# A change to a kernel

A Trainium2 kernel in Tile. Each change is traced through the code before it is run; then its result is given, and at the end why.

## The inputs

From the reference program:

~~~python
D_MODEL = 1024
BATCH = 1
SEQ = 512
DEPTH = 2
DEC_BATCH = 8
DEC_SEQ = 8
PAST_LEN = 4096
PAGE_SIZE = 128
N_META = 16
N_MIXERS = 2
N_LAYERS_A = (DEPTH + 1) // 2
N_LAYERS_B = DEPTH // 2
S5_WIDTH = D_MODEL
S5_GROUP = 16
S5_GROUPS = S5_WIDTH // S5_GROUP
S5_STATE = 64
RG_WIDTH = D_MODEL
RG_BLOCKS = 4
RG_BLOCK = RG_WIDTH // RG_BLOCKS
RG_CONV = 4
RG_C = 8.0
FF_WIDTH = 2816
FF_CONV = 3
DN_ALPHA = (2 * DEPTH) ** 0.25
DN_BETA = (8 * DEPTH) ** -0.25
LN_EPS = 1e-5
kernel_name = "s5_rglru_convffn_deepnorm_meta_step"
~~~

The reference program's inputs, by name, type and shape:

~~~text
x_prompt: float32 [1, 512, 1024]
x_sample: float32 [8, 8, 1024]
state_s5_re: float32 [1, 8, 64, 64]
state_s5_im: float32 [1, 8, 64, 64]
state_rg_h: float32 [1, 8, 1024]
state_rg_conv: float32 [1, 8, 3, 1024]
state_ffn_conv: float32 [2, 8, 2, 5632]
meta_tokens: float32 [16, 1024]
s5_w_in: float32 [1, 1024, 1024]
s5_lam_re: float32 [1, 64, 64]
s5_lam_im: float32 [1, 64, 64]
s5_log_step: float32 [1, 64]
s5_b_re: float32 [1, 64, 64, 16]
s5_b_im: float32 [1, 64, 64, 16]
s5_c_re: float32 [1, 64, 16, 64]
s5_c_im: float32 [1, 64, 16, 64]
s5_d: float32 [1, 1024]
s5_w_out: float32 [1, 1024, 2048]
rg_w_in: float32 [1, 1024, 2048]
rg_conv_w: float32 [1, 4, 1024]
rg_conv_b: float32 [1, 1024]
rg_w_gates: float32 [1, 4, 256, 512]
rg_b_gates: float32 [1, 2048]
rg_lam: float32 [1, 1024]
rg_w_out: float32 [1, 1024, 1024]
ffn_w_up: float32 [2, 1024, 5632]
ffn_conv_w: float32 [2, 3, 5632]
ffn_conv_b: float32 [2, 5632]
ffn_w_down: float32 [2, 2816, 1024]
ln_g: float32 [2, 2, 1024]
ln_b: float32 [2, 2, 1024]
~~~

## The kernel

This version passes the check below. Parts that the changes do not touch are left out, as marked.

~~~python
import math
from contextlib import ExitStack
import concourse.bass as bass
import concourse.tile as tile
from concourse import mybir
from concourse.masks import make_identity
F32 = mybir.dt.float32
F32R = mybir.dt.float32r
I32 = mybir.dt.int32
AF = mybir.ActivationFunctionType
ALU = mybir.AluOpType
P = 128
NT = 592
TP = 528
HALF = 296
C0 = 216
DM = 8
FT = 22
NP = 32
CH = 8
NK = 74
KP = 66
ALPHA = 4.0 ** 0.25
EPS = 1e-5
MAGIC = 1.5 * 2.0 ** 23
GROUPS = ((0, 8), (8, 15), (15, 22))
AHEAD = (8, 15)
NQ = 4
NG = 2 * NQ
SHARED = (2, 5, 7)
CENTER = 4
# ... lines 32 to 34 left out
SM_COLS = dict(fcw=(0, 264), fcb=(264, 352), rcw=(352, 384), rcb=(384, 392), bg=(392, 408), lam=(408, 416),
               lng=(416, 448), lnb=(448, 480), h0=(480, 544), rhist=(544, 736))
SM_N = 736
def ffn_keys(l):
    keys = []
    up = lambda q: [("up", l, q), ("up", l, q + FT)]
    done = 0
    for g, (k0, k1) in enumerate(GROUPS):
        while done < min(k1 + 1, FT):
            keys += up(done)
            done += 1
        keys += [("down", l, g, m) for m in range(DM)]
    return keys
def rg_keys():
    x = lambda n: [("rgin", DM + 2 * n), ("rgin", DM + 2 * n + 1)] if n < 4 else []
    gate = lambda n: [("rgin", 2 * n), ("rgin", 2 * n + 1)] if n < 4 else []
    keys = x(0) + x(1) + gate(0) + [("rgg", 0)]
    for n in range(1, 4):
        keys += x(n + 1) + [("rgg", n)] + gate(n)
    return keys + [("rgout", m) for m in range(DM)]
def trunk(tc, x, xn, s5p, s5bc, smp, fhist, w5i, w5o, wri, wrg, wro, wup, wdn, o_y, o_s5, o_rgh, o_rgc, o_ffc):
    nc = tc.nc
    V, G, A, T = nc.vector, nc.gpsimd, nc.scalar, nc.tensor
    with ExitStack() as ctx:
        cst = ctx.enter_context(tc.tile_pool(name="cst", bufs=1))
        wp = ctx.enter_context(tc.tile_pool(name="wp", bufs=1))
        hlp = ctx.enter_context(tc.tile_pool(name="hlp", bufs=1))
        rp = ctx.enter_context(tc.tile_pool(name="rp", bufs=1))
        RES = [rp.tile([P, NT], F32, name=f"res{m}") for m in range(DM)]
        pp = ctx.enter_context(tc.tile_pool(name="pp", bufs=1, space=bass.MemoryType.PSUM))
        order = [0, 1, 2, 3]
        def psum(i=None):
            i = order[0] if i is None else i
            order.remove(i)
            order.append(i)
            return pp.tile([P, 1024], F32, tag=f"mm{i}", name="mm")
# ... lines 71 to 91 left out
        at = {"load": 0, "hi": 0, "conv": 0, "get": 0}
        def load(to):
            while at["load"] < min(to, len(keys)):
                src, kk = source(keys[at["load"]])
                t = wp.tile([P, 8, P], F32, tag="wraw", name="wraw", bufs=3)
                nc.sync.dma_start(t[:, 0:kk, :], src)
                raw[at["load"]] = (t, kk)
                at["load"] += 1
        def convert_hi(to):
            while at["hi"] < min(to, len(keys)):
                t, kk = raw[at["hi"]]
                hi = wp.tile([P, 8, P], F32R, tag="whi", name="whi", bufs=4)
                A.activation(hi[:, 0:kk, :], t[:, 0:kk, :], AF.Copy)
                ready[at["hi"]] = [hi, None]
                at["hi"] += 1
        def convert_lo(to, eng=V):
            while at["conv"] < min(to, len(keys)):
                t, kk = raw.pop(at["conv"])
                hi = ready[at["conv"]][0]
                lo = wp.tile([P, 8, P], F32R, tag="wlo", name="wlo", bufs=4)
                eng.tensor_tensor(lo[:, 0:kk, :], t[:, 0:kk, :], hi[:, 0:kk, :].bitcast(F32), op=ALU.subtract)
                ready[at["conv"]][1] = lo
                at["conv"] += 1
        def pump(load_to, conv_to, eng=V):
            load(load_to)
            while at["conv"] < min(conv_to, len(keys)):
                convert_hi(at["conv"] + 1)
                convert_lo(at["conv"] + 1, eng)
        def weights(key, ahead=True, eng=V):
            i = at["get"]
            assert keys[i] == key, (keys[i], key)
            at["get"] += 1
            if ahead:
                pump(i + 5, i + 3, eng)
            return ready.pop(i)
        def mm3(out, w, k, xh, xl, start, stop):
            hi, lo = w
            T.matmul(out, hi[:, k, :], xh, start=start, stop=False)
            T.matmul(out, hi[:, k, :], xl, start=False, stop=False)
            T.matmul(out, lo[:, k, :], xh, start=False, stop=stop)
        def part(ps, w, srcs, cols, k0=0, k1=None, first=True, last=True, wk=0):
            k1 = len(srcs) if k1 is None else k1
            into(ps[:, C0 + cols[0]:C0 + cols[1]], w, srcs, cols, k0, k1, first, last, wk)
        def into(out, w, srcs, cols, k0, k1, first, last, wk=0):
            c0, c1 = cols
            for k in range(k0, k1):
                xh, xl = srcs[k]
                mm3(out, w, wk + k, xh[:, c0:c1], xl[:, c0:c1], first and k == k0, last and k == k1 - 1)
        def split(src, hi, lo, scols=slice(0, NT)):
            A.activation(hi[:, scols], src[:, scols], AF.Copy)
            V.tensor_tensor(lo[:, scols], src[:, scols], hi[:, scols].bitcast(F32), op=ALU.subtract)
        ident = cst.tile([P, P], F32, name="ident")
        make_identity(nc, ident)
        ones = cst.tile([P, P], F32, name="ones")
        V.memset(ones, 1.0 / 1024.0)
        sm = cst.tile([P, SM_N], F32, name="sm")
# ... lines 148 to 155 left out
        def hlpair():
            return (hlp.tile([P, NT], F32R, tag="hl", name="hi", bufs=16),
                    hlp.tile([P, NT], F32R, tag="hl", name="lo", bufs=16))
        def expm1_steps(pool, src, shape, name, both=True):
            def t(tag, dt=F32):
                return pool.tile(shape, dt, tag=f"ex_{tag}_{shape[1]}", name=f"{name}_{tag}")
# ... lines 162 to 180 left out
            ex = pool.tile(shape, F32, name=f"{name}_ex")
# ... lines 182 to 189 left out
            res = pool.tile(shape, F32, name=f"{name}_em1")
# ... lines 191 to 193 left out
        def expm1(*args):
            g = expm1_steps(*args)
            while True:
                try:
                    next(g)
                except StopIteration as end:
                    return end.value
        FULL = ((0, HALF), (HALF, NT))
        HX = [hlpair() for _ in range(DM)]
        GY, GL, GW = [None] * DM, {}, {}
        def glu_part(m, h, k1, ahead=True):
            if m not in GW:
                GW[m] = (weights(("s5out", m), ahead), weights(("s5out", m + DM), ahead))
            ps, k0 = GL.pop((m, h), None) or (psum(), 0)
            c0, c1 = FULL[h]
            for i, w in enumerate(GW[m]):
                for k in range(k0, k1):
                    mm3(ps[:, 512 * i:512 * i + HALF], w, k, GY[k][0][:, c0:c1], GY[k][1][:, c0:c1], k == 0, k == DM - 1)
            GL[m, h] = ps, k1
        with ExitStack() as c5:
            dp = c5.enter_context(tc.tile_pool(name="dp", bufs=1, space=bass.MemoryType.DRAM))
            s5 = c5.enter_context(tc.tile_pool(name="s5", bufs=1))
            sp0 = s5.tile([P, S5_N0], F32, name="sp0")
            nc.sync.dma_start(sp0, s5p[:, 0:S5_N0])
            sp1 = s5.tile([P, 2, NP, 8], F32, name="sp1")
            bB = s5.tile([P, DM, 2, NQ * 16], F32, name="bB")
            col = lambda n: sp0[:, S5_COLS[n][0]:S5_COLS[n][1]]
            lre, lim, ls, dsk = col("lre"), col("lim"), col("ls"), col("dsk")
            sb = s5.tile([P, 2 * CH - 1, 16], F32, name="lagsb")
            G.memset(sb[:, 0:CH - 1, :], 0.0)
            diag = s5.tile([P, 16], F32, name="diag")
# ... lines 225 to 227 left out
            bsts = [s5.tile([P, 2, NQ, 32], F32, name=f"bst{b}") for b in range(2)]
            for t in bsts:
                G.memset(t, 0.0)
            sel_a, sel_b = (s5.tile([P, NQ, 16, CH], F32, name=f"sel{n}") for n in range(2))
# ... lines 232 to 239 left out
            apr, api, nai = (s5.tile([P, NP, CH + 1], F32, name=f"ap{n}") for n in range(3))
            G.memset(apr[:, :, 0:1], 1.0)
            G.memset(api[:, :, 0:1], 0.0)
            def wide():
                return s5.tile([P, 2, HALF], F32, tag="t", name="t", bufs=4)
            stage = [RES[k] if k < 4 else wide().rearrange("p a t -> p (a t)") for k in range(DM)]
            def split_x(k, h):
                c = slice(HALF * h, HALF * h + HALF)
                nc.sync.dma_start(stage[k][:, c], x[k, :, c])
                A.activation(HX[k][0][:, c], stage[k][:, c], AF.Copy)
                V.tensor_tensor(HX[k][1][:, c], stage[k][:, c], HX[k][0][:, c].bitcast(F32), op=ALU.subtract)
            S = [P, NP]
            cnt = [0]
            def small(shape=None, dt=F32):
                cnt[0] += 1
                if shape is not None:
                    return s5.tile(shape, dt, name=f"pv{cnt[0]}")
                n, slots = cnt[0], NT // NP
                v = RES[DM - 1 - n // slots][:, NP * (n % slots):NP * (n % slots) + NP]
                return v if dt == F32 else v.bitcast(dt)
            ph8, qr, qi, m8 = small(S, I32), small(S), small(S), small(S)
            quarter = small([P, 1], I32)
            V.memset(quarter, 1 << 30)
            tc_ = small([P, NP, CH // 2])
            def tt(a, b, op, out):
                V.tensor_tensor(out, a, b, op=op)
# ... lines 266 to 285 left out
                    yield V.scalar_tensor_tensor(sn, sn, (-1.0) ** ((d - 1) // 2) / math.factorial(d), z,
                                                 op0=ALU.add, op1=ALU.mult)
                yield V.scalar_tensor_tensor(sn, sn, 1.0, hh, op0=ALU.add, op1=ALU.mult)
                yield V.tensor_scalar(cs, z, 1.0 / math.factorial(12), None, op0=ALU.mult)
                for d in (10, 8, 6, 4, 2):
                    yield V.scalar_tensor_tensor(cs, cs, (-1.0) ** (d // 2) / math.factorial(d), z,
                                                 op0=ALU.add, op1=ALU.mult)
                yield V.tensor_scalar(cs, cs, 1.0, None, op0=ALU.add)
                omc, sth, cth = small(), small(), small()
                yield V.scalar_tensor_tensor(omc, sn, 2.0, sn, op0=ALU.mult, op1=ALU.mult)
                yield V.scalar_tensor_tensor(sth, sn, 2.0, cs, op0=ALU.mult, op1=ALU.mult)
                yield V.tensor_scalar(cth, omc, -1.0, 1.0, op0=ALU.mult, op1=ALU.add)
                em1, mag = yield from expm1_steps(s5, rl, S, "mag")
                nr, ni = small(), small()
                yield tt(em1, cth, ALU.mult, nr)
                yield tt(mag, sth, ALU.mult, ni)
                yield tt(nr, omc, ALU.subtract, nr)
                yield V.tensor_scalar(apr[:, :, 1], nr, 1.0, None, op0=ALU.add)
                yield V.tensor_copy(api[:, :, 1], ni)
                def cmul(a, n, o0):
                    shape = [P, NP, n]
                    ar, ai = (v[:, :, a:a + 1].to_broadcast(shape) for v in (apr, api))
                    xr, xi = (v[:, :, 1:1 + n] for v in (apr, api))
                    outr, outi = (v[:, :, o0:o0 + n] for v in (apr, api))
                    t = tc_[:, :, 0:n]
                    yield tt(ai, xi, ALU.mult, t)
                    yield tt(ar, xr, ALU.mult, outr)
                    yield tt(outr, t, ALU.subtract, outr)
                    yield tt(ai, xr, ALU.mult, t)
                    yield tt(ar, xi, ALU.mult, outi)
                    yield tt(outi, t, ALU.add, outi)
                yield from cmul(1, 1, 2)
                yield from cmul(2, 2, 3)
                yield from cmul(4, 4, 5)
                for r_, t in enumerate((apr, api)):
                    A.activation(apw[:, :, r_], t[:, :, 0:CH].rearrange("p (q i) j -> p q i j", i=NQ), AF.Copy)
                ph1, ph2, ph4 = small(None, I32), small(None, I32), small(None, I32)
                yield V.tensor_scalar(ph1, r, 2.0 ** 31 / math.pi, 2147483520.0, op0=ALU.mult, op1=ALU.min)
                yield V.tensor_tensor(ph2, ph1, ph1, op=ALU.add)
                yield V.tensor_tensor(ph4, ph2, ph2, op=ALU.add)
                yield V.tensor_tensor(ph8, ph4, ph4, op=ALU.add)
                den, t0 = small(), small()
                yield tt(lre, lre, ALU.mult, den)
                yield tt(lim, lim, ALU.mult, t0)
                yield tt(den, t0, ALU.add, den)
                yield V.reciprocal(den, den)
                yield tt(nr, lre, ALU.mult, qr)
                yield tt(ni, lim, ALU.mult, t0)
                yield tt(qr, t0, ALU.add, qr)
                yield tt(qr, den, ALU.mult, qr)
                yield tt(ni, lre, ALU.mult, qi)
                yield tt(nr, lim, ALU.mult, t0)
                yield tt(qi, t0, ALU.subtract, qi)
                yield tt(qi, den, ALU.mult, qi)
                yield V.tensor_scalar(nai, api, -1.0, None, op0=ALU.mult)
                yield tt(mag, mag, ALU.mult, m8)
                yield tt(m8, m8, ALU.mult, m8)
                yield tt(m8, m8, ALU.mult, m8)
            bb = s5.tile([P, DM, 2, NQ, 16], F32, name="bb")
            bT = bB.rearrange("p q a c -> p q (a c)")
            aT = s5.tile([P, DM // 2, P], F32, name="aT")
            apw = RES[4][:, 0:512].rearrange("p (q r i j) -> p q r i j", q=DM, r=2, i=NQ)
            def bbar(a0, a1):
                n = a1 - a0
                shape = [P, n, NQ, 16]
                t = wide()
                t1, t2 = (t[:, i, 0:64 * n].rearrange("p (q i h) -> p q i h", q=n, h=16) for i in range(2))
                qv = [v[:, NQ * a0:NQ * a1].rearrange("p (q i) -> p q i", i=NQ)[:, :, :, None].to_broadcast(shape)
                      for v in (qr, qi)]
                br, bi = (bB[:, a0:a1, a].rearrange("p q (i h) -> p q i h", h=16) for a in range(2))
                for (a, b, op), r in zip(((br, bi, ALU.subtract), (bi, br, ALU.add)), range(2)):
                    V.tensor_tensor(t1, a, qv[0], op=ALU.mult)
                    V.tensor_tensor(t2, b, qv[1], op=ALU.mult)
                    V.tensor_tensor(bb[:, a0:a1, r], t1, t2, op=op)
            sm8 = s5.tile([P, 2, NP, 8], F32, name="sm8")
            m8b = m8[:, :, None].to_broadcast([P, NP, 8])
            hold = s5.tile([P, NP, 2, 9], F32, name="hold")
            sxt = [s5.tile([P, 2, NQ, NK + 1], F32, name=f"sx{b}") for b in range(2)]
            for t in sxt:
                G.memset(t[:, :, :, 0:1], 0.0)
            PD = []
            U, XW, CC, BST, VV, BT, TOE = {}, {}, {}, {}, {}, {}, {}
            UT, UD, GD, PJ, PH, D0, ST, FL = {}, {}, {}, {}, {}, {}, {}, {}
            def by_group(dram):
                return dram.rearrange("c t -> (c t)").rearrange("(g p k) -> p g k", g=NG, k=NK)
            def project(m, h):
                if h == 0:
                    UT[m] = (weights(("s5in", m), False), s5.tile([P, NT], F32, tag="ut", name="ut", bufs=2))
                w, ut = UT[m]
                c0, c1 = FULL[h]
                ps = psum((0, 3)[len(PD) % 2])[:, 0:HALF]
                PD.append(m)
                for k in range(DM):
                    mm3(ps, w, k, HX[k][0][:, c0:c1], HX[k][1][:, c0:c1], k == 0, k == DM - 1)
                PJ[m, h] = ps
            def projected(m, h):
                c0, c1 = FULL[h]
                A.activation(UT[m][1][:, c0:c1], PJ.pop((m, h)), AF.Copy)
                if h == 1:
                    UD[m] = dp.tile([P, NT], F32, name=f"ud{m}")
                    nc.scalar.dma_start(UD[m], UT[m][1])
            def fetch_u(q):
                U[q] = s5.tile([P, NG, NK], F32, tag="u", name="u", bufs=3)
                nc.sync.dma_start(U[q], by_group(UD.pop(q)))
            def phases(a):
                n2 = 2 * NQ
                ph = s5.tile([P, NK, n2], I32, tag="ph", name="ph")
                V.tensor_copy(ph[:, 0, :], ph8[:, n2 * a:n2 * a + n2])
                n = 1
                while n < KP:
                    w = min(n, KP - n)
                    V.tensor_tensor(ph[:, n:n + w, :], ph[:, 0:w, :], ph[:, n - 1:n, :].to_broadcast([P, w, n2]),
                                    op=ALU.add)
                    n += w
                V.tensor_copy(ph[:, KP:NK, :], ph[:, 0:1, :].to_broadcast([P, NK - KP, n2]))
                pc = s5.tile([P, NK, n2], I32, tag="t", name="pc", bufs=4)
                V.tensor_tensor(pc.rearrange("p k q -> p (k q)"), ph.rearrange("p k q -> p (k q)"),
                                quarter.to_broadcast([P, NK * n2]), op=ALU.add)
                PH[a] = ph, pc
            def tables(a):
                for t, c in zip(PH.pop(a), (HALF, 0)):
                    for i in range(2):
                        A.activation(RES[2 * a + i][:, c:c + HALF].rearrange("p (q k) -> p q k", q=NQ),
                                     t[:, :, NQ * i:NQ * i + NQ].rearrange("p k i -> p i k"), AF.Sin,
                                     scale=2 * math.pi / 2.0 ** 32)
            def fetch_c(q):
                CC[q] = s5.tile([P, 256], F32, tag="bc", name="bc", bufs=2)
                nc.sync.dma_start(CC[q], s5bc[q, :, 128:384])
            def assemble(q):
                cc = CC[q].rearrange("p (a i g h) -> p a i g h", a=2, g=2, h=16)
                c = s5.tile([P, 2, NQ, 16], F32, tag="cq", name="cq", bufs=2)
                bst = bsts[q % 2]
                for g in range(2):
                    rows = slice(64 * g, 64 * g + 64)
                    A.activation(c[rows, 0], cc[rows, g, :, g, :], AF.Copy)
                    A.activation(c[rows, 1], cc[rows, 1 - g, :, g, :], AF.Copy, scale=-1.0)
                    for r in range(2):
                        A.activation(bst[rows, r, :, 16 * g:16 * g + 16], bb[rows, q, r], AF.Copy)
                CC[q] = c
            def turn(dst, srcs):
                pt = psum(2)
                for n, s_ in enumerate(srcs):
                    T.transpose(pt[:, n * P:(n + 1) * P], s_, ident)
                n = len(srcs)
                A.activation(dst, pt[:, 0:n * P].rearrange("p (n s) -> p n s", n=n), AF.Copy)
            def turn_b(a0, a1):
                turn(bT[:, a0:a1], [bb[:, q].rearrange("p r i h -> p (r i h)") for q in range(a0, a1)])
            def flip_b(q):
                BT[q] = s5.tile([P, 3, NQ * P], F32, tag="bt", name="bt")
                pt = psum(0 if q > 1 else 1).rearrange("p (r c) -> p r c", r=2)
                for i in range(NQ):
                    for r in range(2):
                        rows = slice(64 * r, 64 * r + 64)
                        T.matmul(pt[:, r, i * P:(i + 1) * P], sel_b[rows, i].rearrange("p h j -> p (h j)"),
                                 bT[rows, q, :], start=True, stop=True)
                FL[q] = pt
            def flipped(q):
                pt = FL.pop(q)
                A.activation(BT[q][:, 0:2], pt, AF.Copy)
                A.activation(BT[q][:, 2], pt[:, 1], AF.Copy, scale=-1.0)
            def spread(q):
                XW[q] = pt = psum(2).rearrange("p (r c) -> p r c", r=2)
                for i in range(NQ):
                    for r in range(2):
                        rows = slice(32 * (q % 2 * 2 + r), 32 * (q % 2 * 2 + r) + 32)
                        T.matmul(pt[:, r, i * P:(i + 1) * P], sel_a[rows, i].rearrange("p h j -> p (h j)"),
                                 aT[rows, q // 2, :], start=True, stop=True)
            def operators(q):
                b3, pt = BT.pop(q), XW[q]
                XW[q] = s5.tile([P, 2, 2, NQ * P], F32, tag="xw", name="xw")
                for r, part in enumerate((b3[:, 0:2], b3[:, 0:3:2])):
                    V.tensor_tensor(XW[q][:, r], part, pt[:, r:r + 1, :].to_broadcast([P, 2, NQ * P]), op=ALU.mult)
            def carries(q):
                c = CC[q]
                VV[q] = v = s5.tile([P, 4, NQ, CH, 16], F32, tag="v", name="v", bufs=2)
                sh = [P, NQ, CH, 16]
                for m, (a, b) in enumerate(((0, apr), (1, api), (0, nai), (1, apr))):
                    G.tensor_tensor(v[:, m], c[:, a, :, None, :].to_broadcast(sh),
                                    b[:, NQ * q:NQ * q + NQ, 1:CH + 1, None].to_broadcast(sh), op=ALU.mult)
            def lags(q):
                v, c, bst = VV[q], CC.pop(q), bsts[q % 2]
                pl = psum(0 if q < DM - 1 else 2)
                for n in range(2):
                    for i in range(NQ):
                        T.matmul(pl[32 * i:32 * i + 32, 0:16], bst[:, n, i, :], c[:, n, i, :], start=n == 0, stop=n == 1)
                for n in range(4):
                    for i in range(NQ):
                        T.matmul(pl[32 * i:32 * i + 32, 16:P], bst[:, n // 2, i, :],
                                 v[:, n, i, 0:CH - 1, :].rearrange("p d h -> p (d h)"), start=n == 0, stop=n == 3)
                BST[q] = pl
            def windows(q):
                pl = BST.pop(q)
                A.activation(sb[:, CH:2 * CH - 1, :].rearrange("p d h -> p (d h)"), pl[:, 16:P], AF.Copy)
                V.scalar_tensor_tensor(sb[:, CH - 1, :], diag, dsk[:, q:q + 1], pl[:, 0:16],
                                       op0=ALU.mult, op1=ALU.add)
                TOE[q] = dp.tile([NG, P, P], F32, name=f"td{q}")
                src = bass.AP(tensor=sb.tensor, offset=sb.offset, ap=[sb.ap[0], [16, CH], [1, P]])
                nc.sync.dma_start(TOE[q].rearrange("g (h j) c -> (g h) j c", j=CH), src)
            def fetch_lags(q):
                lagged = s5.tile([P, NG, P], F32, tag="lagged", name="lagged", bufs=2)
                nc.sync.dma_start(lagged, TOE[q].rearrange("g p c -> p g c"))
                TOE[q] = lagged
            def decays(q):
                d0 = s5.tile([P, NQ, NK], F32, tag="d0", name="d0")
                A.activation(d0, m8[:, NQ * q:NQ * q + NQ, None].to_broadcast([P, NQ, NK]), AF.Copy)
                G.memset(d0[:, :, 0:1], 0.0)
                G.memset(d0[:, :, KP:NK], 0.0)
                D0[q] = d0
            def states(q):
                u, x_ = U[q], XW.pop(q)
                pb, pt = [], psum(1)
                for n, terms in enumerate(((x_[:, 0, 0], x_[:, 1, 1]), (x_[:, 1, 0], x_[:, 0, 1]))):
                    ps = pt[:, 512 * n:512 * n + HALF]
                    for i in range(NQ):
                        for t, w in enumerate(terms):
                            for g in range(2):
                                T.matmul(ps[64 * g:64 * g + 64, NK * i:NK * i + NK],
                                         w[:, P * i + 64 * g:P * i + 64 * g + 64], u[:, 2 * i + g, :],
                                         start=t == 0, stop=t == 1)
                    pb.append(ps)
                ST[q] = pb
            both = [P, 2, HALF]
            def scans(q):
                cs_ = RES[q].rearrange("p (a t) -> p a t", a=2)
                a, b = (v[:, None, :].to_broadcast(both) for v in ST.pop(q))
                m1, m2 = wide(), wide()
                V.tensor_tensor(m1, a, cs_, op=ALU.mult)
                V.tensor_tensor(m2, b, cs_, op=ALU.mult)
                V.tensor_tensor(m1[:, 0], m1[:, 0], m2[:, 1], op=ALU.add)
                V.tensor_tensor(m1[:, 1], m2[:, 0], m1[:, 1], op=ALU.subtract)
                v = m1.rearrange("p a (q k) -> p a q k", q=NQ)[:, :, :, KP:NK]
                V.tensor_tensor(v, v, sm8[:, :, NQ * q:NQ * q + NQ, :], op=ALU.add)
                d0 = D0.pop(q).rearrange("p q k -> p (q k)")
                for r in range(2):
                    V.tensor_tensor_scan(m1[:, r], d0, m1[:, r], 0.0, ALU.mult, ALU.add)
                ST[q] = m1, m2
            def turned(q):
                cs_ = RES[q].rearrange("p (a t) -> p a t", a=2)
                m1, m2 = ST.pop(q)
                m3 = wide()
                V.tensor_tensor(m2, m1[:, 0:1].to_broadcast(both), cs_, op=ALU.mult)
                V.tensor_tensor(m3, m1[:, 1:2].to_broadcast(both), cs_, op=ALU.mult)
                sx = sxt[q % 2]
                quad = lambda t: t.rearrange("p (q k) -> p q k", q=NQ)
                V.tensor_tensor(sx[:, 0, :, 1:NK + 1], quad(m2[:, 0]), quad(m3[:, 1]), op=ALU.subtract)
                V.tensor_tensor(sx[:, 1, :, 1:NK + 1], quad(m2[:, 1]), quad(m3[:, 0]), op=ALU.add)
            def ends(q):
                sx, n = sxt[q % 2], slice(NQ * q, NQ * q + NQ)
                A.activation(hold[:, n].rearrange("p n r s -> p r n s"), sx[:, :, :, KP:NK + 1], AF.Copy)
                A.activation(sx[:, :, :, KP:NK], sp1[:, :, n, :], AF.Copy)
            def outputs(q):
                v, toe, u, sx = VV.pop(q), TOE.pop(q), U.pop(q), sxt[q % 2]
                gu = s5.tile([P, NG, NK], F32, tag="gu", name="gu", bufs=2)
                pt = psum(3)
                ps = [pt[:, 512 * g:512 * g + HALF] for g in range(2)]
                at_ = lambda g, i: ps[g][:, NK * i:NK * i + NK]
                for i in range(NQ):
# ... lines 543 to 554 left out
                GD[q] = dp.tile([P, NT], F32, name=f"gd{q}")
                nc.scalar.dma_start(by_group(GD[q]), gu)
            def fetch_gy(q):
                gd = by_group(GD.pop(q)).rearrange("(j h) g k -> g h j k", j=CH)
                for g in range(NG):
                    nc.sync.dma_start(RES[q][16 * g:16 * g + 16, :].rearrange("p (j k) -> p j k", j=CH), gd[g])
            def run(f, q, *a):
                if 0 <= q < DM:
                    f(q, *a)
            def residual(m0, m1):
                for m in range(m0, m1):
                    nc.sync.dma_start(RES[m], xn[m])
            def gy_views(q):
                return RES[q].rearrange("p (j k) -> p k j", j=CH), [t.rearrange("p (k j) -> p k j", j=CH) for t in GY[q]]
            def gy_hi(q):
                GY[q] = hlpair()
                gy, (hi, lo) = gy_views(q)
                A.activation(hi, gy, AF.Copy)
            def gy_lo(q):
                gy, (hi, lo) = gy_views(q)
                V.tensor_tensor(lo, gy, hi.bitcast(F32), op=ALU.subtract)
            def split_gy(q):
                gy_hi(q)
                gy_lo(q)
            ahead = parameters()
            def some(n):
                for _ in range(n):
                    next(ahead, None)
            def convert_next():
                convert_hi(at["conv"] + 1)
                convert_lo(at["conv"] + 1)
            def projection(m, h):
                project(m, h)
                projected(m, h)
            with tc.manual_schedule():
                some(24)
                for k in range(DM):
                    split_x(k, 0)
                    if k == 0:
                        load(1)
                        convert_next()
                    some(1)
                    if k == 3:
                        load(2)
                project(0, 0)
                convert_next()
                project(1, 0)
                for k in range(DM):
                    split_x(k, 1)
                    some(2)
                load(3)
                nc.sync.dma_start(bB, s5bc[:, :, 0:128].rearrange("q p (a c) -> p q a c", a=2))
                projected(0, 0)
                project(0, 1)
                projected(1, 0)
                some(20)
                convert_next()
                load(4)
                nc.sync.dma_start(sp1, s5p[:, S5_COLS["sre"][0]:S5_COLS["sim"][1]].rearrange(
                    "p (r n s) -> p r n s", r=2, s=8))
                load(5)
                fetch_c(0)
                fetch_c(1)
                project(1, 1)
                projected(0, 1)
                some(20)
                convert_next()
                some(200)
                projected(1, 1)
                projection(2, 0)
                bbar(0, 2)
                projection(2, 1)
                load(6)
                turn(aT, [apw[:, 2 * n:2 * n + 2].rearrange("p q r i j -> p (q r i j)") for n in range(DM // 2)])
                turn_b(0, 2)
                convert_next()
                project(3, 0)
                flip_b(0)
                projected(3, 0)
                flipped(0)
                spread(0)
                phases(0)
                operators(0)
                convert_next()
                load(8)
                project(3, 1)
                fetch_u(0)
                tables(0)
                assemble(0)
                carries(0)
                decays(0)
                projected(3, 1)
                G.tensor_tensor(sm8[:, 0], sp1[:, 0], m8b, op=ALU.mult)
                G.tensor_tensor(sm8[:, 1], sp1[:, 1], m8b, op=ALU.mult)
                bbar(2, 5)
                assemble(1)
                flip_b(1)
                flipped(1)
                convert_next()
                fetch_c(2)
                nc.sync.dma_start(sm, smp)
                projection(4, 0)
                turn_b(2, 5)
                projection(4, 1)
                for s in range(DM):
                    last = s == DM - 1
                    run(ends, s - 1)
                    run(fetch_u, s + 1)
                    run(fetch_c, s + 3)
                    load(min(at["conv"] + 3, 12))
                    if 1 < s < DM - 1:
                        flipped(s + 1)
                    if at["conv"] < 12:
                        convert_hi(at["conv"] + 1)
                    states(s)
                    lags(s)
                    scans(s)
                    windows(s)
                    run(assemble, s + 2)
                    run(gy_hi, s - 3)
                    run(decays, s + 1)
                    if not last:
                        spread(s + 1)
                        operators(s + 1)
                    fetch_lags(s)
                    if s == 0:
                        projection(5, 0)
                        projection(5, 1)
                    if s == 1:
                        projection(7, 0)
                    run(outputs, s - 1)
                    run(fetch_gy, s - 2)
                    turned(s)
                    run(carries, s + 1)
                    run(flip_b, s + 2)
                    if at["conv"] < 12:
                        convert_lo(at["hi"])
                    if s == 0:
                        flipped(2)
                        phases(1)
                        tables(1)
                        convert_next()
                        projection(6, 0)
                        bbar(5, 8)
                        phases(2)
                        tables(2)
                        projection(6, 1)
                        turn_b(5, 8)
                        phases(3)
                        tables(3)
                    if s == 1:
                        projection(7, 1)
                    run(gy_lo, s - 3)
                    if s == 6:
                        GL[0, 0] = psum(0), 0
                        glu_part(0, 0, 4, False)
                a, b = DM - 2, DM - 1
                while at["conv"] < 12:
                    convert_next()
                glu_part(0, 0, 5, False)
                GL[0, 1] = psum(1), 0
                glu_part(0, 1, 5, False)
                ends(b)
                split_gy(a - 1)
                fetch_gy(a)
                residual(0, 4)
                outputs(b)
                load(15)
                GL[1, 0] = psum(2), 0
                glu_part(1, 0, 6, False)
                glu_part(0, 0, 6, False)
                glu_part(0, 1, 6, False)
                fetch_gy(b)
                split_gy(a)
                GL[1, 1] = psum(3), 0
                glu_part(1, 1, 6, False)
                for m in range(2):
                    for h in range(2):
                        glu_part(m, h, b, False)
                st = s5.tile([P, NP, 2, 9], F32, tag="gu", name="st", bufs=2)
                for r in range(2):
                    for g in range(2):
                        A.activation(st[64 * r:64 * r + 64, :, g, :], hold[64 * g:64 * g + 64, :, r, :], AF.Copy)
                nc.sync.dma_start(o_s5, st.rearrange("p n g s -> p (n g) s"))
                residual(4, 7)
                split_gy(b)
                residual(7, 8)
        wk = ctx.enter_context(tc.tile_pool(name="wk", bufs=1))
        def tmp():
            return wk.tile([P, NT], F32, tag="tmp", name="tmp", bufs=11)
        def hltiles():
            return [(wk.tile([P, NT], F32R, tag="hb", name="hi", bufs=16),
                     wk.tile([P, NT], F32R, tag="hb", name="lo", bufs=16)) for _ in range(DM)]
        def stat(tag):
            return wk.tile([P, NT], F32, tag=tag, name=tag)
        class Norm:
            def __init__(self, i, scale=1.0):
                self.i, self.eps = i, scale * EPS
                self.s1, self.s2, self.last, self.rest = stat("s1"), stat("s2"), None, i > 0
            def add(self, m, c):
                cs_ = slice(*c)
                z = RES[m][:, cs_]
                if m == 0:
                    A.activation(self.s2[:, cs_], z, AF.Square)
                    return
                sq = tmp()
                A.activation(sq[:, cs_], z, AF.Square)
                if m == DM - 1 and c[1] == NT and self.rest:
                    self.last = sq
                    return
                G.tensor_tensor(self.s1[:, cs_], RES[0][:, cs_] if m == 1 else self.s1[:, cs_], z, op=ALU.add)
                G.tensor_tensor(self.s2[:, cs_], self.s2[:, cs_], sq[:, cs_], op=ALU.add)
            def mean(self, c):
                self.total(self.pst[:, 0:c[1] - c[0]], self.s1, RES[DM - 1], c)
            def square(self, c):
                self.total(self.pst[:, 512:512 + c[1] - c[0]], self.s2, self.last, c)
            def total(self, out, s, last, c):
                cs_ = slice(*c)
                rest = c[1] == NT and self.rest
                T.matmul(out, ones, s[:, cs_], start=True, stop=not rest)
                if rest:
                    T.matmul(out, ones, last[:, cs_], start=False, stop=True)
            def centered(self, c, act=None, late=None, early=None):
                cs_, n = slice(*c), c[1] - c[0]
                mu, e2 = self.pst[:, 0:n], self.pst[:, 512:512 + n]
                va, rs, t, mc = (tmp()[:, cs_] for _ in range(4))
                A.activation(t, mu, AF.Square)
                A.activation(mc, mu, AF.Copy)
                if act:
                    act()
                V.tensor_tensor(va, e2, t, op=ALU.subtract)
                V.tensor_scalar(va, va, 0.0, self.eps, op0=ALU.max, op1=ALU.add)
                A.activation(rs, va, AF.Abs_reciprocal_sqrt)
                if late:
                    late()
                for m in range(CENTER, DM):
                    G.tensor_tensor(RES[m][:, cs_], RES[m][:, cs_], mc, op=ALU.subtract)
                left = list(range(CENTER))
                def center(n):
                    for m in left[:n]:
                        V.tensor_tensor(RES[m][:, cs_], RES[m][:, cs_], mu, op=ALU.subtract)
                    del left[:n]
# ... lines 797 to 805 left out
            def apply(self, m, c, hl=None, out=None):
# ... lines 807 to 809 left out
                if hl is None:
                    y = out(m, c)
                    if c[1] == NT and m in SHARED:
                        G.tensor_tensor(z, z, self.rs, op=ALU.mult)
                        V.tensor_scalar(y, z, gm, bm, op0=ALU.mult, op1=ALU.add)
                    else:
                        V.scalar_tensor_tensor(z, z, gm, self.rs, op0=ALU.mult, op1=ALU.mult)
                        A.activation(y, z, AF.Identity, bias=bm)
# ... lines 818 to 822 left out
            def low(self, m, c, hl):
                cs_ = slice(*c)
                hi, lo = hl[m]
                V.scalar_tensor_tensor(lo[:, cs_], RES[m][:, cs_], lnb[:, self.i, m:m + 1], hi[:, cs_].bitcast(F32),
                                       op0=ALU.add, op1=ALU.subtract)
            def applied(self, c, hl, out, between=None):
                for m in range(DM + 1):
                    if m < DM:
                        self.apply(m, c, hl, out)
                    if m and hl is not None:
                        self.low(m - 1, c, hl)
                    for f in (between or {}).get(m, ()):
                        f()
            def offsets(self, c0):
                for m in range(DM):
                    z = RES[m][:, c0:NT]
                    later.append((z, lnb[:, self.i, m:m + 1]))
        later = []
        def catch_up(n):
            for z, bm in later[:n]:
                G.tensor_scalar(z, z, bm, None, op0=ALU.add)
            del later[:n]
        def skewed(ms, prod, evac, norm, cols, hl, nxt, n, cuts, plan, slots=None, out=None, tail=4):
# ... lines 846 to 852 left out
            def pair(i, h):
                if slots is not None and i < 2:
                    ps = psum()
                    for j in (0, 1):
                        slots[end[i + 2 * j], h] = ps[:, 512 * j:512 * j + cols[h][1] - cols[h][0]]
            opened = []
            turn = list(order)
            with tc.manual_schedule():
# ... lines 861 to 868 left out
                prod(m, 1, 0, cuts[0])
                norm.pst = psum()
                norm.mean(cols[0])
                prod(m, 1, cuts[0], cuts[1])
# ... lines 873 to 875 left out
                prod(end[1], 1, 0, n)
                early = (lambda: evac(m, 1)) if tail == 4 else None
                norm.centered(cols[0], late=plan.get("late"), early=early)
                if tail == 4:
                    prod(end[2], 1, 0, n)
                def second(i):
                    evac(end[i], 1)
                    if tail == 4 and i == 1:
                        prod(end[3], 1, 0, n)
                todo = {k: [f if callable(f) else lambda i=f: second(i) for f in fs]
                        for k, fs in plan.items() if isinstance(k, int)}
                norm.applied(cols[0], hl, out, todo)
                c = cols[0]
                for i, key in zip((turn[1], turn[3]), nxt):
                    opened.append((psum(i), weights(key, False)))
                norm.pst = psum(turn[2])
                for k in range(DM):
                    for o in opened:
# ... lines 894 to 897 left out
                if nxt:
                    opened.append((psum(turn[0]), weights(nxt[2], False)))
                    part(*opened[2], hl, c)
                order.remove(turn[2])
# ... lines 902 to 916 left out
        def whole(slots, m, cols):
            ps = psum()
            for h, (c0, c1) in enumerate(cols):
                slots[m, h] = ps[:, C0 + c0:C0 + c1]
            slots[m, None] = ps[:, C0 + cols[0][0]:C0 + cols[1][1]]
        scr = cst.tile([P, 1], F32, name="scr")
        V.memset(scr, 1.0)
        def convert(to, eng=V):
            convert_hi(to)
            convert_lo(to, eng)
        norm = Norm(0, 4.0)
        def glu_prod(m, h, k0, k1, ahead=True):
            if (m, h) == (1, 0):
                pump(16, 14)
            glu_part(m, h, k1, ahead)
        def glu_evac(m, h):
            ps = GL.pop((m, h))[0]
            cs_ = slice(HALF * h, HALF * h + HALF)
            t = tmp()
            A.activation(t[:, cs_], ps[:, 512:512 + HALF], AF.Tanh, scale=0.5)
            V.scalar_tensor_tensor(t[:, cs_], t[:, cs_], 1.0, ps[:, 0:HALF], op0=ALU.add, op1=ALU.mult)
            V.scalar_tensor_tensor(RES[m][:, cs_], RES[m][:, cs_], 2.0 * ALPHA, t[:, cs_], op0=ALU.mult, op1=ALU.add)
            norm.add(m, FULL[h])
# ... lines 940 to 945 left out
        def ffn(l, *args):
            with tc.tile_pool(name=f"ff{l}", bufs=1) as fp:
                return ffn_in(fp, l, *args)
        def ffn_in(fp, l, HL, u0, d0, i_norm, hl_out, opened, nxt, out):
            uc = ((u0, HALF), (HALF, NT))
            dc = ((d0, HALF), (HALF, NT))
            hist = fp.tile([P, 2 * FT, 8, 2], F32, name="hist")
            nc.scalar.dma_start(hist, fhist[l])
            w0b = fcw[:, l, :, 0, None].to_broadcast([P, 2 * FT, 8])
            w1b = fcw[:, l, :, 1, None].to_broadcast([P, 2 * FT, 8])
            th = fp.tile([P, 2 * FT, 8], F32, name="th")
# ... lines 957 to 960 left out
            stg = fp.tile([P, 2 * FT, 9, 2], F32, name="stg")
            acts = {}
            ups = dict(zip((0, FT, 1), opened))
            def conv(m):
                ps, _ = ups.pop(m)
                X = lambda a, b: ps[:, C0 + a:C0 + b]
# ... lines 967 to 980 left out
            def finish_pair(q, av):
                ag = conv(q + FT)
                A.activation(ag[:, d0:NT], ag[:, d0:NT], AF.Gelu_apprx_tanh)
                V.tensor_tensor(av[:, d0:NT], av[:, d0:NT], ag[:, d0:NT], op=ALU.mult)
                if q in AHEAD:
                    pair = tuple(fp.tile([P, NT], F32R, tag="act", name="act", bufs=4) for _ in range(2))
                else:
                    pair = hlpair()
                split(av, *pair, slice(d0, NT))
                acts[q] = pair
            def up_pair(q):
                for m in (q, q + FT):
                    if m not in ups:
                        ups[m] = (psum(), weights(("up", l, m)))
                        for c in uc:
                            part(*ups[m], HL, c)
                    if m == q:
                        av = conv(m)
                finish_pair(q, av)
            norm = Norm(i_norm)
            done = 0
            for g, (k0, k1) in enumerate(GROUPS):
# ... lines 1003 to 1009 left out
                def prod(m, h, k0, k1, ahead=True, src=src, g=g, held=held, slots=slots, n=n):
                    if m not in held:
                        held[m] = weights(("down", l, g, m), ahead)
                    into(slots[m, h], held[m], src, dc[h], k0, k1, k0 == 0, k1 == n)
                def evac(m, h=None, g=g, slots=slots):
                    c0, c1 = dc[h] if h is not None else (d0, NT)
                    z = RES[m][:, c0:c1]
                    X = slots.pop((m, h))
                    if g == 0:
                        V.scalar_tensor_tensor(z, z, ALPHA, X, op0=ALU.mult, op1=ALU.add)
                    else:
                        V.tensor_tensor(z, X, z, op=ALU.add)
                    if g == len(GROUPS) - 1:
                        norm.add(m, dc[h])
                if g < len(GROUPS) - 1:
                    for m in range(DM):
                        whole(slots, m, dc)
# ... lines 1027 to 1039 left out
                nc.sync.dma_start(o_ffc[l], stg)
                hl = hltiles() if hl_out else None
                opened = skewed(list(range(3, DM)), prod, evac, norm, dc, hl, nxt, n, (4, 6),
                                PLAN if nxt else {0: [1], 3: [2], 4: [3]}, slots, out)
            return hl, opened
        PLAN = {"late": lambda: convert_hi(at["conv"] + 2),
# ... lines 1046 to 1049 left out
        sc = lambda name, n: wk.tile([P, n], F32, name=name)
# ... lines 1051 to 1068 left out
        hc = wk.tile([P, DM, 8, 3], F32, name="hc")
# ... lines 1070 to 1076 left out
        rgc = wk.tile([P, DM, 9, 3], F32, name="rgc")
        rgh = wk.tile([P, DM, 9], F32, name="rgh")
        rgs = ExitStack()
        rg = rgs.enter_context(tc.tile_pool(name="rg", bufs=1))
        YH, XC, GT = [], {}, {}
        gcols = ((U1, HALF), (HALF, NT))
        def rg_x(m, ps):
            X = lambda a, b: ps[:, C0 + a:C0 + b]
            w = [rcw[:, m, k:k + 1] for k in range(4)]
            xc = rg.tile([P, NT], F32, tag="xc", name="xc", bufs=4)
            with tc.high_priority() if m >= 4 else ExitStack():
                A.activation(xc, X(0, NT), AF.Identity, scale=w[3], bias=rcb[:, m:m + 1])
                sa = xc[:, TP:NT].rearrange("p (s q) -> p s q", q=8)
# ... lines 1090 to 1096 left out
            hi = rg.tile([P, NT], F32R, tag="xs", name="xhi", bufs=8)
            lo = rg.tile([P, NT], F32R, tag="xs", name="xlo", bufs=8)
            split(xc, hi, lo)
            XC[m] = (xc, hi, lo)
        def rg_gate(m, ps):
            gt = rg.tile([P, NT], F32, tag="gt", name="gt", bufs=3)
            A.activation(gt[:, U1:NT], ps[:, C0 + U1:C0 + NT], AF.Gelu_apprx_tanh)
            GT[m] = gt
        def rg_lru(n):
# ... lines 1106 to 1108 left out
            for m in (2 * n, 2 * n + 1):
                cell = []
                for mo in (m - 2 * n, m - 2 * n + 2):
                    ps = psum()
                    for c0, c1 in FULL:
                        for k in range(2):
# ... lines 1115 to 1134 left out
                ini = wk.tile([P, 8], F32, tag="ini", name="ini", bufs=2)
# ... lines 1136 to 1142 left out
        def rg_out(n, hs):
            for m, t in zip((2 * n, 2 * n + 1), hs):
                (V if n else G).tensor_tensor(t[:, U1:NT], t[:, U1:NT], GT[m][:, U1:NT], op=ALU.mult)
                yh, yl = hlpair()
                split(t, yh, yl, slice(U1, NT))
                YH.append((yh, yl))
        first = dict(zip((DM, DM + 1, DM + 2), opened))
        def rg_pair(n, base, cols, done):
            for m in (2 * n, 2 * n + 1) if n < 4 else ():
                if base + m in first:
                    ps, _ = first.pop(base + m)
                else:
                    ps, w = psum(), weights(("rgin", base + m))
                    for c in cols:
                        part(ps, w, HL2, c)
                done(m, ps)
# ... lines 1159 to 1169 left out
        held, slots = {}, {}
        def ro_prod(m, h, k0, k1, ahead=True):
            if m not in held:
                held[m] = weights(("rgout", m), ahead)
            into(slots[m, h], held[m], YH, gcols[h], k0, k1, k0 == 0, k1 == DM)
        def ro_evac(m, h):
            c0, c1 = gcols[h]
            z = RES[m][:, c0:c1]
            V.scalar_tensor_tensor(z, z, ALPHA, slots.pop((m, h)), op0=ALU.mult, op1=ALU.add)
            norm.add(m, gcols[h])
# ... lines 1180 to 1194 left out
        def out_tile(m, c):
            n = c[1] - c[0]
            if m % 2 == 0:
                pairs[m // 2, c] = tmp()[:, 0:2 * n].rearrange("p (m t) -> p m t", m=2)
            return pairs[m // 2, c][:, m % 2]
        def store_out(m, c):
            nc.sync.dma_start(o_y[m - 1:m + 1, :, c[0] - 16:c[1] - 16].rearrange("m p t -> p m t"),
                              pairs.pop((m // 2, c)))
        ffn(1, HL3, U1, 16, 3, False, opened, (), out_tile)
def kernel(**inputs):
# ... lines 1205 to 1208 left out
    E = 1024
# ... lines 1210 to 1212 left out
    def tiled(w):
        k, m = w.shape
        return w.reshape(k // P, P, m // P, P).transpose(2, 1, 0, 3)
    def state(v):
        return v.reshape(NP, P, -1).transpose(1, 0, 2).reshape(P, -1)
    def stacked(re, im):
        return np.concatenate([re, im], 1).transpose(1, 0, 2)
# ... lines 1220 to 1231 left out
    def chan(v):
        v = v.reshape(v.shape[:-1] + (-1, P))
        return np.moveaxis(v, -1, 0)
# ... lines 1235 to 1255 left out
    for n, v in ins.items():
        v = np.ascontiguousarray(v)
        arrays[f"in_{n}"] = v
        args.append(nc.dram_tensor(f"in_{n}", v.shape, mybir.dt.from_np(v.dtype), kind="ExternalInput").ap())
    for n, s in outs.items():
        args.append(nc.dram_tensor(n, s, F32, kind="ExternalOutput").ap())
# ... lines 1262 to 1274 left out
~~~

## The check

Each version is built for the chip and then run in the instruction-level simulator with its race detector on. The run must end, and the outputs must be finite and agree with the reference within bounds. A version can fail by a data race, a semaphore race, a deadlock, NaN or inf, wrong values, a read of memory that it has not written, or a refusal by the build. The simulator fills memory that was never written with NaN and refuses most reads of bytes that still belong to an earlier tile. Tile gives a tile its slot at its first write; tiles of one tag take their slots in the order in which the code first writes them, while other ready work may be reordered; a deadlock over slots is found when the kernel is built.

## Change 1, to the kernel above

~~~diff
--- before.py
+++ after.py
@@ -373,7 +373,7 @@
                     UT[m] = (weights(("s5in", m), False), s5.tile([P, NT], F32, tag="ut", name="ut", bufs=2))
                 w, ut = UT[m]
                 c0, c1 = FULL[h]
-                ps = psum((0, 3)[len(PD) % 2])[:, 0:HALF]
+                ps = psum((0, 3)[(len(PD) + (m > 4)) % 2])[:, 0:HALF]
                 PD.append(m)
                 for k in range(DM):
                     mm3(ps, w, k, HX[k][0][:, c0:c1], HX[k][1][:, c0:c1], k == 0, k == DM - 1)
@@ -432,7 +432,7 @@
                 turn(bT[:, a0:a1], [bb[:, q].rearrange("p r i h -> p (r i h)") for q in range(a0, a1)])
             def flip_b(q):
                 BT[q] = s5.tile([P, 3, NQ * P], F32, tag="bt", name="bt")
-                pt = psum(0 if q > 1 else 1).rearrange("p (r c) -> p r c", r=2)
+                pt = psum(0 if q > 2 else 1).rearrange("p (r c) -> p r c", r=2)
                 for i in range(NQ):
                     for r in range(2):
                         rows = slice(64 * r, 64 * r + 64)
@@ -679,6 +679,7 @@
                     fetch_lags(s)
                     if s == 0:
                         projection(5, 0)
+                        convert_next()
                         projection(5, 1)
                     if s == 1:
                         projection(7, 0)
~~~

### Trace

1. The hunks.
 - `project`: the bank index becomes `(len(PD) + (m > 4)) % 2`. For m = 5, 6, 7 this swaps tags `mm0` and `mm3`.
 - `flip_b`: the test becomes `q > 2`, so only `flip_b(2)` moves, from `mm0` to `mm1`.
 - Loop, s = 0: a `convert_next()` between `projection(5, 0)` and `projection(5, 1)`. It touches tags `wraw`, `whi`, `wlo` and the counters `at["hi"]`, `at["conv"]`.

2. Does the extra conversion overrun the weight slots? Before the loop `convert_next()` runs 7 times, so conv = hi = 7, and `load(8)` has run. At s = 0, `load(min(at["conv"] + 3, 12))` gives `load(10)`: raw 7, 8, 9 in three `wraw` slots. `convert_hi(8)` then writes hi 7.

3. The added call does `convert_hi(8)`, which is empty as hi is 8, and `convert_lo(8)`, which writes lo 7. Lo 7 reuses the slot of lo 3 out of four; the matmuls of `project(3, ...)` precede it. The later `convert_lo(at["hi"])` is now empty, and the next `convert_next()` makes entry 8 as before. The Vector operands are the same SBUF tiles at the same partitions. Only lo 7 moves earlier, ahead of its read in `project(7, 0)`. This closes on the counters.

4. Does `flip_b(2)` collide in `mm1`? At s = 0 `states(0)` takes `psum(1)` and `scans(0)` is its last reader, in both `tensor_tensor` calls on a and b. `flip_b(2)` follows, near the end of s = 0. `flipped(2)` reads it in the `if s == 0` block, before `states(1)` takes `mm1`. Each half of `pt` is 512 fp32, one bank, as in the other flips. No overlap here.

5. The projection banks by hand. Projects 0 to 4 append ten entries, so PD has length 10 at `project(5, 0)`.
 - (5,0): (10+1)%2 = 1, `mm3`.
 - (5,1): (11+1)%2 = 0, `mm0`.
 - (6,0): `mm3`; (6,1): `mm0`.
 - (7,0): (14+1)%2 = 1, `mm3`; (7,1): (15+1)%2 = 0, `mm0`.

 The former order put (7,0) on `mm0` and (7,1) on `mm3`.

6. Are (5,·) and (6,·) clear? `mm3` was last used by `projection(4, 1)`, whose `projected` read it. `mm0` was used by `lags(0)`, read by `windows(0)` before `projection(5, 0)`. `projection` reads its bank at once, so (6,0) on `mm3` and (6,1) on `mm0` find their predecessors finished. `turn_b(5, 8)` takes `mm2`, after `operators(1)` read the spread. These close.

7. s = 1. `states(1)` takes `mm1`; `lags(1)` takes `mm0`, read by `windows(1)`; `spread(2)` takes `mm2`. `projection(7, 0)` takes and reads `mm3`, then `outputs(0)` takes `mm3`. The body of `outputs` is partly left out, but nothing below depends on it.

8. Next in s = 1 comes `run(flip_b, s + 2)`, that is `flip_b(3)`. As 3 > 2, it takes `mm0` and stores the tile in `FL[3]`. Its only readers are the two activations of `flipped(3)`. The line `if 1 < s < DM - 1:` is false at s = 1, so these are issued at s = 2.

9. Between them stands `if s == 1: projection(7, 1)`, now on `mm0`. The pool has `bufs=1`, so its first matmul needs the slot that `FL[3]` holds until `flipped(3)`. Under `with tc.manual_schedule():` the code order is the engine order on its face. On ScalarE, `projected(7, 1)` stands before `flipped(3)`, and the Trainium skill gives that queue as strict FIFO.

10. The cycle: the matmul of `project(7, 1)` waits for the release by `flipped(3)`; `flipped(3)` stands behind `projected(7, 1)`; `projected(7, 1)` waits for that matmul. Could the former assignment have had the same cycle? There (7,1) used `mm3`, whose previous user `outputs(0)` belongs to an earlier call, and (7,0) used `mm0` before `flip_b(3)`. The cycle is new.

11. Could moving `flipped(3)` forward break it? `BT[3]` is free after `operators(2)`, so the operation would be ready, but that needs the manual schedule to be reordered. No other order is printed.

12. Forecast: the weight and `flip_b(2)` changes are harmless; the bank swap reaches `project(7, 1)` while `FL[3]` still owns `mm0`. A slot deadlock found at the build is expected. The remaining doubt is whether the scheduler would hoist `flipped(3)`.

Verdict before the run: it deadlocks (chance of passing: 7 in 100).

### Result

The version deadlocked.

~~~text
DeadlockException: Deadlock detected!
Tile mm_1276 (needed by I-1277, InstMatmult from kernel.py::129) is waiting for a slot of tag 'mm0' of pool 'pp' (bufs=1); all of that tag's slots are held by mm_1265.
If the tiles on a line above must be live at the same time, raise bufs= for their tag or give some of them another tag.
  line 1263, in kernel: with tile.TileContext(nc) as tc:
~~~

## Trying a fix

Steps 9 and 10 found it: mm_1265 is likely the tile of `flip_b(3)`, and mm_1276, written by I-1277 through `mm3`, that of `project(7, 1)`, both tagged `mm0` with bufs=1. Issuing `projection(7, 1)` before that flip keeps the swapped banks.

~~~diff
--- before.py
+++ after.py
@@ -688,4 +688,6 @@
                     turned(s)
                     run(carries, s + 1)
+                    if s == 1:
+                        projection(7, 1)
                     run(flip_b, s + 2)
                     if at["conv"] < 12:
@@ -704,6 +706,4 @@
                         phases(3)
                         tables(3)
-                    if s == 1:
-                        projection(7, 1)
                     run(gy_lo, s - 3)
                     if s == 6:
~~~

`project(7, 1)` now finds `mm0` last read by `windows(1)`, and its own reader follows at once. `flip_b(3)` then holds `mm0` until `flipped(3)`, which precedes `lags(2)`. `turned(1)` and `carries(2)` use no PSUM slot. Conversion counts stay: entry 11 takes the slots of entry 7 at s = 3, after both halves. The left-out body of `outputs` is a small risk, as it already preceded this projection. Chance of passing: 93 in 100.

The patched version passed the check.

The run confirms that the slot wait is gone and no second fault follows in the simulator; the patched version was not run on a chip. The patch cures the fault for the check and keeps every line of the change's three hunks. It gives up the old place of `flip_b(3)` ahead of `projection(7, 1)`. Keeping the swap to m = 5 and 6 was another place to mend, untested.

## Why change 1 failed

A tag with `bufs=1` has one slot, and Tile gives it to a later tile only after the last accessor of the earlier one. A call that needs the slot must therefore not stand between that tile's writer and its last reader when that reader is placed, on an engine, behind the call or behind an instruction that waits for it, as `flipped(3)` is behind `projected(7, 1)` on ScalarE. This comes from the code's `bufs=1`, its `tc.manual_schedule()` and the build's message.

Before the change the calls stood in the same order, but `15 % 2 = 1` sent `project(7, 1)` to `mm3`.

On a chip. The build stops while the instructions are being ordered, so no program exists and nothing reaches a chip.

The trace in hindsight. The forecast was right, by the real cause. Steps 8 to 10 decided it, and they hold. The counts hold too: seven earlier conversions, PD length 10 after `projection(4, 1)`, and the bank list of step 5.

The failing run settles step 11's open doubt: `flipped(3)` was not moved forward to free the slot. Step 7 left aside the partly left-out body of `outputs`, which does not carry the finding. The patched version passed with the weight and `flip_b(2)` changes in place, which agrees with step 12 calling them harmless, though no run tested either alone.

To carry over. When a change moves a call to another single-buffered tag, list for each affected call the tile last placed on that tag and check that its final reader does not stand behind the call, or behind an instruction that waits for the call, on any engine, including readers deferred to the next loop trip. Issuing that reader before the call is the plain way to ensure it.
